# A change to a kernel

A Trainium2 kernel in raw Bass. Each change is traced through the code before it is run; then its result is given, and at the end why.

## The inputs

From the reference program:

~~~python
D_MODEL = 1024
BATCH = 1
SEQ = 512
DEPTH = 2
DEC_BATCH = 8
DEC_SEQ = 8
PAST_LEN = 4096
PAGE_SIZE = 128
EPS = 1e-6
NEG_BIG = -1e30
D_PLE = 256
GROUP_WIDTH = D_MODEL // 4
A_HEADS = 4
A_DK = GROUP_WIDTH // A_HEADS
A_DV = GROUP_WIDTH // A_HEADS
A_WIDTH = A_HEADS * A_DV
A_CHUNK = 16
B_HEADS = 4
B_DK = GROUP_WIDTH // B_HEADS
B_DV = GROUP_WIDTH // B_HEADS
B_WIDTH = B_HEADS * B_DV
B_QKV = 2 * B_HEADS * B_DK + B_WIDTH
B_CONV = 4
B_CHUNK = 64
C_WIDTH = GROUP_WIDTH
C_CONV = 31
D_GROUPS = 4
D_WIDTH = GROUP_WIDTH
D_GC = D_WIDTH // D_GROUPS
POOL_WINDOWS = (2, 4, 8, 16)
POOL_BUF = 15
MIX_WIDTH = A_WIDTH + B_WIDTH + C_WIDTH + D_WIDTH
IN_SIZES = (A_HEADS * A_DK, A_HEADS * A_DK, A_WIDTH, A_WIDTH, B_QKV, B_WIDTH, B_HEADS, B_HEADS, 2 * C_WIDTH, D_WIDTH)
IN_COLS = 2 * A_HEADS * A_DK + 2 * A_WIDTH + B_QKV + B_WIDTH + 2 * B_HEADS + 2 * C_WIDTH + D_WIDTH
PEER_HEADS = 8
PEER_NKEYS = 128
PEER_N = PEER_NKEYS * PEER_NKEYS
PEER_DKEY = 128
PEER_TOPK = 16
~~~

The reference program's inputs, by name, type and shape:

~~~text
x_prompt: float32 [1, 512, 1024]
x_sample: float32 [8, 8, 1024]
state_hgrn: float32 [2, 8, 4, 64, 64]
state_gdn: float32 [2, 8, 4, 64, 64]
state_gdn_conv: float32 [2, 8, 3, 768]
state_conf_conv: float32 [2, 8, 30, 256]
state_pool: float32 [2, 8, 15, 256]
p_prompt: float32 [2, 1, 512, 256]
p_sample: float32 [2, 8, 8, 256]
norm_mix: float32 [2, 1024]
w_in: float32 [2, 1024, 2824]
hgrn_lb_logits: float32 [2, 256]
hgrn_norm: float32 [2, 256]
gdn_conv_w: float32 [2, 4, 768]
gdn_a_log: float32 [2, 4]
gdn_dt_bias: float32 [2, 4]
gdn_norm: float32 [2, 64]
conf_dw_w: float32 [2, 31, 256]
conf_dw_b: float32 [2, 256]
conf_ln_g: float32 [2, 256]
conf_ln_b: float32 [2, 256]
pool_w: float32 [2, 4, 64, 64]
pool_scale: float32 [2, 256]
w_out: float32 [2, 1024, 1024]
norm_ffn: float32 [2, 1024]
peer_wq: float32 [2, 1024, 1024]
peer_keys: float32 [2, 8, 2, 128, 64]
peer_u: float32 [2, 16384, 1024]
peer_v: float32 [2, 16384, 1024]
norm_ple: float32 [2, 1024]
ple_gate_w: float32 [2, 1024, 1024]
ple_proj_w: float32 [2, 256, 1024]
norm_final: float32 [1024]
~~~

## The kernel

This version passes the check below. Parts that the changes do not touch are left out, as marked.

~~~python
from contextlib import ExitStack
import numpy as np
import concourse.bass as bass
from concourse import mybir
F32 = mybir.dt.float32
F32R = mybir.dt.float32r
U32 = mybir.dt.uint32
ALU = mybir.AluOpType
ACT = mybir.ActivationFunctionType
AX = mybir.AxisListType.X
D = 1024
KT = D // 128
# ... lines 13 to 17 left out
TOK = SEQ + SAM
# ... lines 19 to 78 left out
TMPW = 13271
# ... lines 80 to 83 left out
FM = ["ca0", "cb0", "ca1", "cb1", "p0", "p1", "f0", "f1", "q0", "q1",
      "k0", "k1", "k2", "k3", "k4", "k5", "ga0", "ga1", "gb0", "gb1"]
FM_FIRST = 10
NFM = len(FM)
TMW = 256 + 8
NWF = 3
# ... lines 90 to 118 left out
    at, parts, n = {}, [], 0
    for name, a in put.items():
        a = np.asarray(a, np.float32)
        at[name] = (n, a.shape[1])
# ... lines 123 to 138 left out
class Engine:
    def __init__(self, eng, name, counts):
        self.eng, self.name, self.counts, self.waited = eng, name, counts, {}
    def wait_ge(self, sem, value):
        if value > self.waited.get(id(sem), 0):
            self.waited[id(sem)] = value
            self.eng.wait_ge(sem, value)
    def did(self, ins, *label):
        self.counts.up(self.name, 1, label)
    def sent(self, name, ins, *label):
        self.counts.up(name, 16, label)
def trunk(nc, din, dout, gates_dram, gelus_dram, known):
# ... lines 151 to 156 left out
    def sem(name):
        if name not in sems:
            sems[name] = ctx.enter_context(nc.semaphore(name))
        return sems[name]
    def at(*label):
        return 1 if known is None else known["marks"][label][1]
    def made(*label):
        return (sem("pe_done"), 1) if known is None else (sem(known["marks"][label][0]), at(*label))
    def count(name):
        return counts.now.get(name, 0)
    CAT, _ = constants()
    CONSTW = sum(w for _, w in CAT.values())
    place = {}
    def memory(scope, name, size, kind=F32):
        place.update(tensor=scope.enter_context(nc.sbuf_tensor(name, [128, size], kind)), at=0, size=size)
    PS = ctx.enter_context(nc.psum_tensor("banks", [128, 8, 512], F32))
    def region(*shape):
        n = int(np.prod(shape))
        a = place["tensor"][:, place["at"]:place["at"] + n]
        place["at"] += n
        assert place["at"] <= place["size"], (place["at"], place["size"])
        if len(shape) == 2:
            return a.rearrange("p (a b) -> p a b", a=shape[0])
        if len(shape) == 3:
            return a.rearrange("p (a b c) -> p a b c", a=shape[0], b=shape[1])
        if len(shape) == 4:
            return a.rearrange("p (a b c d) -> p a b c d", a=shape[0], b=shape[1], c=shape[2])
        return a
    memory(ctx, "kept", NT * D + CONSTW + PARW + 16 + 12)
# ... lines 186 to 191 left out
    memory(phase_n, "normed", 2 * D)
# ... lines 193 to 198 left out
    memory(phase_x, "x", KT * TOK)
# ... lines 200 to 214 left out
    phase = ExitStack()
    memory(phase, "mixers", MIXW)
    MIXT = region(KT, TOK)
    WFbase = place["at"]
    WF = region(NWF, D)
    WT = region(KT, TMW)
    Wbase = place["at"]
# ... lines 222 to 228 left out
    place["at"] = Wbase + KT * D
# ... lines 230 to 232 left out
    VT = region(NT, 256)
    BA = region(NT, 8)
    TMP = place["at"]
    CU = region(2, CW + NB * CWS)
    CS = region(2, TOK)
    CY = region(2, TOK)
    PX = region(2, PW + NB * PWS)
    PA = region(2, PW + NB * PWS)
    PB = region(2, PW + NB * PWS)
    XH_AT = TMP + TMPW - KT * TOK
    assert place["at"] <= XH_AT
    place["at"] = TMP
    KLOW = region(2, TOK)
    EE = region(2, TOK)
    QP = region(2, 2, TOK)
    KDT = region(2, 256)
    XC = region(6, TOK)
# ... lines 250 to 255 stand in the diff
    ST = region(4, 4, 128)
    assert place["at"] <= 4 * TOK
    place["at"] = WFbase
    DQ = region(NT, 4, 128)
    RH1 = region(NT, 4, 64)
    RH2 = region(NT, 4, 64)
    KDEC = region(NT, 4, 64)
    QDT = region(NT, 2, 128)
    GSP = region(2, 2, 128)
    XI = region(NT, 4, 128)
    W2T = region(NT, 2, 128)
    UU = region(2, 4, 64)
    GSQ = region(2, 128)
    GRT = region(2, 128)
    GON = region(2, 128)
    place["at"] = TMP + TMPW - KT * D
    WO = region(KT, D)
# ... lines 273 to 281 left out
    assert XH_AT <= TMP + 9815 and place["at"] <= TMP + TMPW
# ... lines 283 to 288 left out
    phase.close()
    phase = ExitStack()
    part = ExitStack()
    memory(part, "peer_scores", UNION)
    QT = region(HEADS, TOK)
    WQ = region(NWF, D)
# ... lines 295 to 308 left out
    memory(phase, "peer_gates", UNION)
# ... lines 310 to 317 left out
    memory(phase, "peer_x_parts", 2 * KT * TOK, F32R)
    XR = region(2, KT, TOK)
    memory(phase, "u_parts", 4 * D, F32R)
    UR = region(2, 2, D)
    stage_size = 4 * D + 2 * DW + 2 * 256 + 3 * PW3 + 4 * SLOTS + 4 * GSLOTS
    memory(phase, "u_stage", stage_size)
# ... lines 324 to 338 left out
    phase.close()
    phase = ExitStack()
    memory(phase, "ple_gap", UNION)
    SG = region(2, D)
    TP = region(2, D)
    memory(phase, "ple", KT * D + 2 * D + 2 * TOK + D)
# ... lines 345 to 348 left out
    phase.close()
    phase_x.close()
    phase = ExitStack()
    memory(phase, "gated_parts", NVB * 2 * PW3, F32R)
    HR = region(NVB, 2, PW3)
    memory(phase, "gated", NVB * PW3)
    GE = region(NVB, PW3)
    memory(phase, "v_parts", NVB * 2 * D, F32R)
    VR = region(NVB, 2, D)
    memory(phase, "v_stage", NVB * D)
# ... lines 359 to 361 left out
    phase.close()
    phase_n.close()
    phase = ExitStack()
    memory(phase, "high_n", 2 * D, F32R)
    HIGH_N = region(2, D)
    memory(phase, "parts_a", KT * TOK, F32R)
    PARTS_A = region(4, D)
    memory(phase, "high_c", UNION, F32R)
    place["at"] = HEADS * TOK
    HIGH_C = region(2, D)
    memory(phase, "x_parts_gap", 2 * KT * TOK)
    memory(phase, "u_raw", 4 * D)
    RAW_U = region(2, 2, D)
    memory(phase, "low_s", stage_size, F32R)
    LOW_S = region(2, D)
    place["at"] = ud_at
    PARTS_D = region(2, D)
    phase.close()
    phase = ExitStack()
# ... lines 381 to 387 stand in the diff
    place["at"] = NWF * D
    HIGH_WT = region(2, D)
    memory(phase, "zq_kf_gap", 2 * 2 * TOK)
    memory(phase, "high_la", 2 * 2 * TOK, F32R)
    HIGH_LA = region(D)
    place["at"] = 0
    WTH = region(KT, TMW)
    memory(phase, "lf_gap", 2 * TOK)
    memory(phase, "high_el", 2 * 2 * TOK, F32R)
# ... lines 397 to 410 stand in the diff
    par_at, n = {}, 0
    for name, w in PARAMS:
        par_at[name] = (n, w)
        n += w
    def par(name):
        o, w = par_at[name]
        return PAR[:, o:o + w]
    ident, ones = const("ident"), const("ones")
    member_s = const("same_s").rearrange("p (b w) -> p b w", w=NS)[:, :, 0]
    def tiles_columns(c0, w):
        return ((128, c0, c0 + 4 * w), (SAM, c0 + 4 * w, c0 + 5 * w))
    LOGA, BETA, QKR, QKI, EG, EKD, GPB, NEG_G, EB, LNB = 0, 60, 80, 120, 160, 180, 200, 220, 240, 260
    MEMB, TOTP, TOTS = 280, 320, 328
    def small(i, c0, w=4, R=None):
        return GSM[0:R or ROWS[i], c0 + w * i:c0 + w * i + w]
    HEADS_AT = ((), (0,), (1,), (2,), (3,), (SAMPLE,), ())
    LEVEL_TILES = [[i for i in range(NT) if l < LEVELS[i == SAMPLE]] for l in range(7)]
# ... lines 428 to 437 left out
        fills["order"].append(label)
        fills["banks"][label] = b
        fills["n"] += 1
        return PS[:, b, :]
    def bank(*label):
        return PS[:, 0 if known is None else known["banks"][label], :]
    pe_done, act_done, dve_done, pool_done = sem("pe_done"), sem("act_done"), sem("dve_done"), sem("pool_done")
    d_u = [sem(f"u_loaded{i}") for i in range(11)]
    u_hi, u_low, u_low_dve = sem("u_hi"), sem("u_low"), sem("u_low_dve")
    u_done, u_gelu, nat_done, nat_gelu = sem("u_done"), sem("u_gelu"), sem("nat_done"), sem("nat_gelu")
    d_gelu = [sem(f"gelu_stored{i}") for i in range(2)]
    d_nat = [sem(f"natural_stored{i}") for i in range(2)]
    d_gate = [sem(f"gates_stored{i}") for i in range(2)]
    oh_chosen, oh_ready, scattered, gates_copied = sem("oh_chosen"), sem("oh_ready"), sem("scattered"), sem("gates_copied")
    d_v = [sem(f"v_loaded{i}") for i in range(NVB)]
    d_ge = [sem(f"gelu_loaded{i}") for i in range(NVB)]
# ... lines 454 to 463 stand in the diff
    d_weight = [sem(f"weights_gathered{c}") for c in range(GSLOTS // CHUNK)]
    PAIR_RAW = [UA[:, 2:4], UD, US, RAW_U[:, :, 1]]
    PAIR_PARTS = [(PARTS_A[:, 0:2], PARTS_A[:, 2:4]), (HIGH_N, PARTS_D), (HIGH_C, LOW_S), (UR[:, :, 0], UR[:, :, 1])]
    LATE_RAW = [XN[:, 1], US[:, 0], US[:, 1]]
    LATE_PARTS = [(PARTS_D[:, 0], PARTS_D[:, 1]), (UR[:, 0, 0], UR[:, 0, 1]), (UR[:, 1, 0], UR[:, 1, 1])]
    def u_place(n):
        if n < NKEYS:
            slot = n // 2 % 4
            high, low = PAIR_PARTS[slot]
            return PAIR_RAW[slot][:, n % 2], high[:, n % 2], low[:, n % 2]
        q = n - NKEYS
        return LATE_RAW[q % 3], LATE_PARTS[q % 3][0], LATE_PARTS[q % 3][1]
    def u_loaded(L, n):
        if n < NKEYS:
            return d_u[n % 8], 16 * (NKEYS // 8 * L + n // 8 + 1)
        q = n - NKEYS
# ... lines 480 to 516 left out
    def unit_banks(u):
        l, c, T = unit_of(u)
        return 3 if l is None else 2 if T == TOK else 1
# ... lines 520 to 540 left out
            return [here]
        return [here, (halo_s(t, c, width, halo_w, step), bank_s(b), slice(SEQ, TOK), True)]
    def bc(ap, axis, n):
        u = ap.unsqueeze(axis)
        shape = list(u.shape)
        shape[axis] = n
        return u.broadcast_to(shape)
    block = ctx.enter_context(nc.Block())
    @block.sync
    def _(eng):
        sp = Engine(eng, "sp_done", counts)
        def load_params(L):
            sp.sent("params_loaded", eng.dma_start(PAR, din["params"][L]).then_inc(sem("params_loaded"), 16), "params", L)
        for i in range(NT - 1):
            sp.sent(f"h{i}_loaded", eng.dma_start(H[:, i, :], din["x_prompt"][COL[i]:COL[i] + 128, :]).then_inc(sem(f"h{i}_loaded"), 16), "x", i)
            if i == 0:
                load_params(0)
# ... lines 558 to 564 stand in the diff
                load_params(L)
            load_wf(L, 0)
            load_wf(L, 1)
            sp.sent("wt_loaded", eng.dma_start(WT, din["w_tm"][L]).then_inc(sem("wt_loaded"), 16), "wt", L)
            load_wf(L, 2)
        for L in range(DEPTH):
            if L == 0:
                first_weights(0)
            else:
# ... lines 574 to 580 stand in the diff
                        sp.sent(f"cu{c}_loaded", eng.dma_start(CU[:, c, CW:].rearrange("p (b w) -> p b w", b=NB)[:, :, 0:CCONV - 1], din["s_conf"][L, :, c]).then_inc(sem(f"cu{c}_loaded"), 16), "cu", L, c)
                        sp.sent(f"px{c}_loaded", eng.dma_start(PX[:, c, PW:].rearrange("p (b w) -> p b w", b=NB)[:, :, 0:POOLB], din["s_pool"][L, :, c]).then_inc(sem(f"px{c}_loaded"), 16), "px", L, c)
                    for c in range(6):
                        sp.sent(f"qr{c}_loaded", eng.dma_start(QR[:, c, QW:].rearrange("p (b w) -> p b w", b=NB)[:, :, 0:BCONV - 1], din["s_qkv"][L, :, c]).then_inc(sem(f"qr{c}_loaded"), 16), "qr", L, c)
            sp.wait_ge(pe_done, at("filled", "xt", 3 * L, NT - 1, 1))
            sp.sent("hs_loaded", eng.dma_start(HS[:, :, :, :], din["s_hgrn"][L]).then_inc(sem("hs_loaded"), 16), "hs", L)
            for c in range(2):
                sp.wait_ge(dve_done, at("cu_ready", L, c))
                sp.wait_ge(sem(f"cu{c}_loaded"), at("cu", L, c))
                sp.sent("conf_stored", eng.dma_start(dout["conf_p"][L, :, c], CU[:, c, SEQ:CW]).then_inc(sem("conf_stored"), 16))
                sp.sent("conf_stored", eng.dma_start(dout["conf_s"][L, :, c], CU[:, c, CW:].rearrange("p (b w) -> p b w", b=NB)[:, :, NS:CWS]).then_inc(sem("conf_stored"), 16), "conf_out", L, c)
            for c in range(2):
                sp.wait_ge(dve_done, at("px_ready", L, c))
                sp.wait_ge(sem(f"px{c}_loaded"), at("px", L, c))
# ... lines 595 to 602 stand in the diff
                sp.sent("qkv_stored", eng.dma_start(dout["qkv_p"][L, :, c], QR[:, c, SEQ:QW]).then_inc(sem("qkv_stored"), 16))
                sp.sent("qkv_stored", eng.dma_start(dout["qkv_s"][L, :, c], QR[:, c, QW:].rearrange("p (b w) -> p b w", b=NB)[:, :, NS:QWS]).then_inc(sem("qkv_stored"), 16), "qkv_out", L, c)
            sp.wait_ge(pe_done, at("w_in", L))
            sp.sent("gs_loaded", eng.dma_start(GS[:, :, :, :], din["s_gdn"][L]).then_inc(sem("gs_loaded"), 16), "gs", L)
            sp.wait_ge(dve_done, at("hs_prompt", L))
            for hh in range(2):
                r = slice(64 * hh, 64 * hh + 64)
                sp.sent("hs_p_stored", eng.dma_start(dout["hgrn_p"][L, r], HSP[r, 4, :, r]).then_inc(sem("hs_p_stored"), 16), *(("hs_out", L) if hh else ()))
            sp.wait_ge(dve_done, at("hs_sample", L))
            sp.sent("hs_s_stored", eng.dma_start(dout["hgrn_s"][L], HS[:, :, :, :]).then_inc(sem("hs_s_stored"), 16), "hs2_out", L)
            sp.wait_ge(dve_done, at("gs_sample", L))
            sp.sent("gs_s_stored", eng.dma_start(dout["gdn_s"][L], GS[:, :, :, :]).then_inc(sem("gs_s_stored"), 16), "gs2_out", L)
            sp.wait_ge(pe_done, at("levels", L))
            for k in (0, 4, 6, 2):
                sp.sent(f"wo{k}_loaded", eng.dma_start(WO[:, k:k + 2, :], din["w_out"][L, :, k:k + 2]).then_inc(sem(f"wo{k}_loaded"), 16), "wo", L, k)
            sp.wait_ge(dve_done, at("gs_prompt", L))
            for hh in range(2):
                r = slice(64 * hh, 64 * hh + 64)
                sp.sent("gs_p_stored", eng.dma_start(dout["gdn_p"][L, r], GSP[r, 0, :, r]).then_inc(sem("gs_p_stored"), 16), *(("gs_out", L) if hh else ()))
            sp.wait_ge(pe_done, at("filled", "go", L, SAMPLE - 1))
            for j in range(KT):
                if j >= NWF:
                    sp.wait_ge(dve_done, at("wq_low", L, j - NWF))
                sp.sent(f"wf{j % NWF}_loaded", eng.dma_start(WQ[:, j % NWF, :], din["peer_wq"][L, j]).then_inc(sem(f"wf{j % NWF}_loaded"), 16), "wqload", L, j)
                if j == 0:
                    sp.sent("keys_loaded", eng.dma_start(KEYS, din["peer_keys"][L]).then_inc(sem("keys_loaded"), 16), "keys", L)
            def load_u(n):
                if n < NKEYS:
# ... lines 631 to 633 left out
                    elif p == 0:
                        sp.wait_ge(dve_done, at("xr", L))
                    elif p == 1:
                        sp.wait_ge(pe_done, at("filled", "xt", 3 * L + 1, NT - 1, 1))
                    elif p == 2:
# ... lines 639 to 649 left out
                eng.dma_start(u_place(n)[0], din["peer_ut"][L, row]).then_inc(u_loaded(L, n)[0], 16)
# ... lines 651 to 662 left out
            for j in range(NKEYS):
# ... lines 664 to 667 left out
                eng.dma_start(VS[:, s, :], din["peer_v"][L, j]).then_inc(d_v[s], 16)
# ... lines 669 to 681 left out
                if j >= 16 and j % 8 == 0 and (j - 16) // 8 < KT:
                    k = (j - 16) // 8
                    sp.wait_ge(u_done, NKEYS * (L + 1))
                    sp.sent(f"wg{k}_loaded", eng.dma_start(WG[:, k, 0:512], din["ple_gate"][L, :, k, 0:512]).then_inc(sem(f"wg{k}_loaded"), 16), "wg", L, k)
                if j == 90:
                    sp.sent("wp_loaded", eng.dma_start(WP, din["ple_proj"][L]).then_inc(sem("wp_loaded"), 16), "wp", L)
                if j == 100:
                    sp.sent("pt_loaded", eng.dma_start(PT, din["p_t"][L]).then_inc(sem("pt_loaded"), 16), "pt", L)
            sp.sent("wg_late", eng.dma_start(WG[:, :, 512:1024], din["ple_gate"][L, :, :, 512:1024]).then_inc(sem("wg_late"), 16), "wg_late", L)
            if L + 1 < DEPTH:
                first_weights(L + 1)
            else:
                sp.sent("gf_loaded", eng.dma_start(GF, din["norm_final"]).then_inc(sem("gf_loaded"), 16), "gf")
        for i in range(NT):
            sp.wait_ge(dve_done, at("y", i))
            dst = dout["y_prompt"][COL[i]:COL[i] + 128, :] if i < SAMPLE else dout["y_sample"]
            sp.sent(f"y{i % 2}_stored", eng.dma_start(dst, XN[0:ROWS[i], i % 2, :]).then_inc(sem(f"y{i % 2}_stored"), 16), "y_out", i)
# ... lines 699 to 701 left out
    def _(eng):
        pe = Engine(eng, "pe_done", counts)
        mm = eng.matmul
        PARTS = ((0, 0), (1, 0), (0, 1))
        def row_tiles_change(ins):
            pe.did(ins.then_inc(pe_done, 1))
            pe.wait_ge(pe_done, count("pe_done"))
        def turn(u, i):
            R = ROWS[i]
            pe.wait_ge(dve_done, at("xn", u, i))
            if u == 0 and i == 0:
                pe.wait_ge(sem("const_loaded"), at("consts"))
            for half in range(2):
                pe.wait_ge(*bank_free())
                b = fill("xt", u, i, half).rearrange("p (k r) -> p k r", k=4)
                for k in range(4):
                    ins = eng.transpose(b[:, k, 0:R], XN[0:R, i % 2, (4 * half + k) * 128:(4 * half + k + 1) * 128],
# ... lines 719 to 725 stand in the diff
            for i in range(3) if part == "p" else range(NT):
                pe.wait_ge(*made("x_low", L, i))
            pe.wait_ge(*bank_free())
            b = fill("z", L, j, part)
            for k in range(KT):
# ... lines 731 to 737 stand in the diff
            if part == "s":
                counts.same(("fm", L, j), ("filled", "z", L, j, "s"))
        def feature_tile(L, j):
            feature_half(L, j, "p")
            feature_half(L, j, "s")
        def head_norm(L, i, kind, SQ):
            R = ROWS[i]
            pe.wait_ge(act_done, at(kind + "_sq", L, i))
            if kind == "g":
                b = bank("go", L, i).rearrange("p (c r) -> p c r", c=4)[:, 2:4]
            else:
                pe.wait_ge(*bank_free())
                b = fill("h_ms", L, i).rearrange("p (c r) -> p c r", c=4)
            for c in range(2):
                ins = mm(b[:, c, 0:R], const("halves"), SQ[:, c, 0:R], start=True, stop=True)
            pe.did(ins.then_inc(pe_done, 1), "filled", kind + "_ms", L, i)
        for L in range(DEPTH):
# ... lines 755 to 762 left out
            for j in range(2, FM_FIRST):
# ... lines 764 to 793 left out
            def pair_scores(u):
                l, c, T = unit_of(u)
                left = KF if l is None else KLOW
                if l is None:
# ... lines 798 to 853 left out
            def head_sums(i):
# ... lines 855 to 859 left out
                elif i:
# ... lines 861 to 876 left out
                elif i:
# ... lines 878 to 908 left out
            feature_tile(L, FM_FIRST)
            over_channels("cmean", CY)
            pool_out()
            feature_tile(L, FM_FIRST + 1)
            over_channels("cvar", CQ)
            feature_tile(L, FM_FIRST + 2)
            for p in range(HUNITS // 2):
                if FM_FIRST + 3 + p < NFM:
                    feature_tile(L, FM_FIRST + 3 + p)
# ... lines 918 to 923 left out
            counts.same(("w_in", L), ("fm", L, NFM - 1))
# ... lines 925 to 1104 left out
            def projected_first(i, half):
# ... lines 1106 to 1111 left out
                for k in (0, 1, 4, 5, 6, 7):
                    if k % 2 == 0:
                        pe.wait_ge(sem(f"wo{k}_loaded"), at("wo", L, k))
# ... lines 1115 to 1330 left out
            for k in range(KT):
                pe.wait_ge(sem(f"wg{k}_loaded"), at("wg", L, k))
# ... lines 1333 to 1376 left out
    def _(eng):
        act = Engine(eng, "act_done", counts)
        A = eng.activation
        def rms(u, i):
# ... lines 1381 to 1387 left out
            elif u and u % 3 == 0:
# ... lines 1389 to 1391 left out
            act.did(A(SS[0:R, 5 + i:6 + i], SS[0:R, i:i + 1], ACT.Sqrt, scale=1.0 / D, bias=const("eps")[0:R]).then_inc(act_done, 1), "rms", u, i)
        def copy_out(label, dst, src_part, func=ACT.Copy, **kw):
# ... lines 1394 to 1396 left out
        def head_squares(L, i):
# ... lines 1398 to 1401 left out
            act.did(A(HO[:, i, :, 0:R], b[:, 0:2, 0:R], ACT.Copy).then_inc(act_done, 1))
            act.did(A(HSQ[:, i, :, 0:R], b[:, 0:2, 0:R], ACT.Square).then_inc(act_done, 1), "drained", "ho", L, i)
            counts.same(("h_sq", L, i), ("drained", "ho", L, i))
        def head_roots(L, i):
# ... lines 1406 to 1410 left out
            act.did(A(HRT[:, :, 0:R], b[:, 0:2, 0:R], ACT.Sqrt, scale=1.0 / 64, bias=const("eps")).then_inc(act_done, 1), "drained", "h_ms", L, i)
        def take(L, j):
# ... lines 1413 to 1417 left out
            for part in "ps":
# ... lines 1419 to 1425 left out
                elif kind == "p":
                    for dst, piece, _, last in padded_parts(part, PX, c, PW, POOLB, PWS, b):
                        act.did(A(dst, piece, ACT.Copy).then_inc(act_done, 1), *(("drained",) + label if last else ()))
                elif kind == "k":
                    for dst, piece, _, last in padded_parts(part, QR, c, QW, BCONV - 1, QWS, b):
                        act.did(A(dst, piece, ACT.Copy).then_inc(act_done, 1), *(("drained",) + label if last else ()))
                elif kind == "f":
                    act.did(A(pick(LF), src, ACT.Sigmoid).then_inc(act_done, 1))
                    act.did(A(pick(KF), src, ACT.Sigmoid, scale=-1.0).then_inc(act_done, 1), "drained", *label)
                elif kind == "ga":
                    act.did(A(pick(GA), src, ACT.Sigmoid).then_inc(act_done, 1), "drained", *label)
                elif kind == "q":
                    act.did(A(pick(ZQ), src, ACT.Silu).then_inc(act_done, 1), "drained", *label)
                elif kind == "gb":
                    act.did(A(pick(GB), src, ACT.Silu).then_inc(act_done, 1), "drained", *label)
        def x_high(L, i):
# ... lines 1442 to 1456 stand in the diff
                for i in range(3):
# ... lines 1458 to 1476 stand in the diff
                    act.wait_ge(act_done, at("wt_high", L))
                    act.did(A(WTL, WTH.bitcast(F32), ACT.Copy, scale=-1.0).then_inc(act_done, 1), "wt_negated", L)
            for i in range(NT):
                R = ROWS[i]
                act.wait_ge(pe_done, at("filled", "zt", L, i))
                b = bank("zt", L, i)
                act.did(A(VT[0:R, i, :], b[0:R, 0:256], ACT.Copy).then_inc(act_done, 1))
                act.did(A(BA[0:R, i, :], b[0:R, 256:264], ACT.Copy).then_inc(act_done, 1), "drained", "zt", L, i)
            counts.same(("vt", L), ("drained", "zt", L, NT - 1))
            act.wait_ge(dve_done, at("hf", L))
            act.did(A(LF[:, :, :], LF[:, :, :], ACT.Ln).then_inc(act_done, 1), "hlog", L)
            act.did(A(GSM[:, 40:44], par("alog"), ACT.Exp).then_inc(act_done, 1), "ealog", L)
# ... lines 1489 to 1495 stand in the diff
                for part, c0, c1 in (("p", 0, SEQ), ("s", SEQ, TOK)):
                    act.wait_ge(pe_done, at("filled", "py", L, c, part))
                    b = bank("py", L, c, part)
# ... lines 1499 to 1505 stand in the diff
            act.did(A(KD[:, :, :], KD[:, :, :], ACT.Exp).then_inc(act_done, 1), "hkde", L)
            for part, c0, c1 in (("p", 0, SEQ), ("s", SEQ, TOK)):
                act.wait_ge(pe_done, at("filled", "cvar", L, part))
                b = bank("cvar", L, part)
                act.did(A(CQ[:, 0, c0:c1], b[:, 0:c1 - c0], ACT.Sqrt, scale=1.0 / 256, bias=const("eps")).then_inc(act_done, 1), "drained", "cvar", L, part)
            act.wait_ge(dve_done, at("cyn", L))
            for c in range(2):
                act.did(A(MIXT[:, 4 + c, :], CY[:, c, :], ACT.Silu, scale=par("cgain")[:, c:c + 1],
                          bias=par("cshift")[:, c:c + 1]).then_inc(act_done, 1), *(("cout", L) if c == 1 else ()))
            act.wait_ge(dve_done, at("dte1", L))
            act.did(A(GSM[:, 20:40], GSM[:, 20:40], ACT.Ln).then_inc(act_done, 1), "dtl", L)
            act.did(A(GSM[:, BETA:BETA + 20].rearrange("p (i h) -> p i h", i=NT), BA[:, :, 0:4], ACT.Sigmoid).then_inc(act_done, 1), "beta", L)
            act.wait_ge(pool_done, at("q_zero", L))
            for c in range(2):
                for hh in range(2):
                    r = slice(64 * hh, 64 * hh + 64)
                    act.did(A(QP[r, c, hh, :], ZQ[r, c, :], ACT.Copy).then_inc(act_done, 1), *(("q_plain", L, c) if hh else ()))
            def unit_exp(u):
                l, c, T = unit_of(u)
                act.wait_ge(dve_done, at("e_in", L, u))
                v = halves(EE[:, u % 2], l, T)
                act.did(A(v[:, :, 0, :], v[:, :, 0, :], ACT.Exp, scale=-1.0).then_inc(act_done, 1))
                act.did(A(v[:, :, 1, :], v[:, :, 1, :], ACT.Exp).then_inc(act_done, 1), "e", L, u)
            def turned_out(i):
                R = ROWS[i]
                act.wait_ge(pe_done, at("filled", "kdt", L, i))
                b = bank("kdt", L, i)
                if i >= 2:
# ... lines 1534 to 1544 stand in the diff
                if p == HUNITS // 2 - 2:
                    act.wait_ge(pe_done, at("filled", "gg", L))
                    b = bank("gg", L)
                    for R, c0, c1 in tiles_columns(0, 4):
                        act.did(A(GSM[0:R, EG + c0:EG + c1], b[0:R, c0:c1], ACT.Exp).then_inc(act_done, 1), *(("eg", L) if c0 else ()))
                    act.did(A(GSM[:, TOTP:TOTP + 24], b[:, 64:88], ACT.Exp).then_inc(act_done, 1), "tot", L)
                if p == 0:
                    act.wait_ge(dve_done, at("betac", L))
                    act.did(A(GSM[:, LNB:LNB + 20], GSM[:, LNB:LNB + 20], ACT.Ln).then_inc(act_done, 1), "lnb", L)
            turned_out(0)
            for c in range(6):
                act.wait_ge(dve_done, at("qr_ready", L, c))
                act.did(A(XC[:, c, :], XC[:, c, :], ACT.Silu).then_inc(act_done, 1), "xc", L, c)
                if c == 0:
                    turned_out(1)
            counts.same(("xc", L), ("xc", L, 5))
            act.wait_ge(pe_done, at("filled", "ss", L))
# ... lines 1562 to 1580 left out
            def keys_turned(i):
                R = ROWS[i]
                for part, n in ((0, 4), (1, 2)):
# ... lines 1584 to 1588 left out
                    act.did(A(dst[:, :, 0:R], b[:, 0:n, 0:R], ACT.Copy).then_inc(act_done, 1), "drained", "qkt", L, i, part)
# ... lines 1590 to 1596 left out
            def decayed_keys(i):
# ... lines 1598 to 1600 left out
                act.did(A(W2T[:, i, :, 0:R], b[:, 0:2, 0:R], ACT.Copy, scale=-1.0).then_inc(act_done, 1), "drained", "w2", L, i)
            def sample_step(l):
                if l == 3:
                    decayed_keys(SAMPLE)
                if l == 4:
# ... lines 1606 to 1608 left out
                    act.did(A(UT[:, :, 0:SAM], b[:, 0:2, 0:SAM], ACT.Copy).then_inc(act_done, 1), "drained", "ut", L, SAMPLE)
# ... lines 1610 to 1621 left out
            def roots(i):
# ... lines 1623 to 1627 left out
                act.did(A(GRT[:, :, 0:R], b[:, 0:2, 0:R], ACT.Sqrt, scale=1.0 / 64, bias=const("eps")).then_inc(act_done, 1), "drained", "g_ms", L, i)
            for l in range(7):
                for i in LEVEL_TILES[l]:
                    if l:
                        R, n = ROWS[i], LEVEL_AT[l, i]
                        if l >= 2:
                            act.wait_ge(pe_done, at("filled", "tt", L, i, l))
                            b = bank("tt", L, i, l).rearrange("p (h t) -> p h t", h=4)
                            act.did(A(TI[0:R, i, :, 0:R], b[0:R, :, 0:R], ACT.Copy).then_inc(act_done, 1), "drained", "tt", L, i, l)
# ... lines 1637 to 1642 left out
                        act.did(A(PI[0:R, n % RING, :, 0:R], b[0:R, :, 0:R], ACT.Copy).then_inc(act_done, 1), "drained", "pi", L, i, l)
# ... lines 1644 to 1654 left out
            def wq_high(j):
                if j >= 2:
                    act.wait_ge(pe_done, at("filled", "qt", L, j - 2, "s"))
                act.wait_ge(sem(f"wf{j % NWF}_loaded"), at("wqload", L, j))
                act.did(A(UR[:, j % 2, 0, :], WQ[:, j % NWF, :], ACT.Copy).then_inc(act_done, 1), "wq_high", L, j)
            def xr_high(i):
                cols = slice(COL[i], COL[i] + ROWS[i])
                act.wait_ge(dve_done, at("drained", "xt", 3 * L + 1, i, 1))
                act.did(A(XR[:, 0, :, cols], XT[:, :, cols], ACT.Copy).then_inc(act_done, 1), "xr_high", L, i)
            def queries(j, part):
# ... lines 1665 to 1667 left out
                act.did(A(QT[:, j, c0:c1], b[:, 0:c1 - c0], ACT.Copy).then_inc(act_done, 1), "drained", "qt", L, j, part)
            def high_u(n):
# ... lines 1670 to 1678 left out
                raw, high, _ = u_place(n)
                A(high, raw, ACT.Copy).then_inc(u_hi, 1)
# ... lines 1681 to 1693 left out
            for j in range(2, KT):
# ... lines 1695 to 1697 left out
                elif j == KT - 2:
# ... lines 1699 to 1704 left out
            def scores(pos):
# ... lines 1706 to 1708 left out
                if i == SPLIT:
                    for p in range(2):
# ... lines 1711 to 1713 left out
                        act.did(A(dst[:, :, p, :], b.rearrange("p (h n) -> p h n", h=4), ACT.Copy).then_inc(act_done, 1), "drained", "sc", L, i, p)
                    return
                for g in range(4):
# ... lines 1717 to 1719 left out
                    act.did(A(dst[:, 4 * (g // 2):4 * (g // 2) + 4, g % 2, :],
                              b.rearrange("p (h n) -> p h n", h=4), ACT.Copy).then_inc(act_done, 1), "drained", "sc", L, i, g)
# ... lines 1722 to 1729 left out
            def natural_pair(p):
# ... lines 1731 to 1737 left out
                elif p + 3 == PAIRS:
# ... lines 1739 to 1752 left out
            for pos, i in enumerate(TILES):
# ... lines 1754 to 1760 left out
                if i in SPREAD:
                    act.wait_ge(pe_done, at("filled", "it", L, i))
                    b = bank("it", L, i).rearrange("p (c r) -> p c r", c=4)
                    act.did(A(IT[:, :, COL[i] - DENSE0:COL[i] - DENSE0 + ACROSS[i]], b[:, 0:3, 0:ACROSS[i]], ACT.Copy).then_inc(act_done, 1), "drained", "it", L, i)
# ... lines 1765 to 1774 left out
            for u in range(UNITS):
# ... lines 1776 to 1778 left out
                for q in range(2):
                    act.wait_ge(scattered, 2 * (UNITS * L + u) + q + 1)
                    c = 8 * m + 4 * q
                    A(GBUF[:, b % 2, :, c:c + 4], PS[:, 4 + (u % 2) * 2 + q, :].rearrange("p (t i) -> p i t", t=4),
                      ACT.Copy).then_inc(gates_copied, 1)
                for q in rows_of_unit(u):
                    later_row(q)
            def v_row(j):
# ... lines 1787 to 1790 left out
                A(VR[:, s, 0, :], VS[:, s, :], ACT.Copy).then_inc(v_hi, 1)
                act.wait_ge(gated, n + 1)
                A(HR[:, s, 0, :], GE[:, s, :], ACT.Copy).then_inc(h_hi, 1)
# ... lines 1794 to 1827 left out
            if L + 1 < DEPTH:
                x_high(L + 1, 0)
                wf_high(L + 1, 0)
            sigmoid(3, 1)
            rms(3 * L + 3, 3)
            if L + 1 < DEPTH:
                x_high(L + 1, 1)
                wf_high(L + 1, 1)
            sigmoid(SAMPLE, 0)
            if L + 1 < DEPTH:
                x_high(L + 1, 2)
            sigmoid(SAMPLE, 1)
            rms(3 * L + 3, SAMPLE)
            if L + 1 < DEPTH:
                x_high(L + 1, 3)
    @block.gpsimd
    def _(eng):
# ... lines 1845 to 1851 stand in the diff
                wf_low(L, 1)
                pool.wait_ge(dve_done, at("ple_done", L - 1))
            for c in range(2):
                pool.did(eng.memset(CU[:, c, 0:CCONV - 1], 0.0).then_inc(pool_done, 1))
                pool.did(eng.memset(PX[:, c, 0:POOLB], 0.0).then_inc(pool_done, 1))
            for c in range(6):
                pool.did(eng.memset(QR[:, c, 0:BCONV - 1], 0.0).then_inc(pool_done, 1))
            pool.wait_ge(pool_done, count("pool_done"))
# ... lines 1860 to 1868 stand in the diff
                        eng.dma_start(WTL[:, ks], din["w_tm"][L, :, ks].bitcast(F32R), accum_op=ALU.add).then_inc(d_wtlow, 16)
            pool.wait_ge(act_done, at("cout", L))
            pool.wait_ge(act_done, at("pout", L))
            pool.wait_ge(sem("conf_stored"), at("conf_out", L, 1))
            pool.wait_ge(sem("pool_stored"), at("pool_out", L, 1))
            pool.did(eng.memset(QP, 0.0).then_inc(pool_done, 1), "q_zero", L)
            pool.did(eng.memset(KLOW, 0.0).then_inc(pool_done, 1))
# ... lines 1876 to 1883 stand in the diff
                else:
                    pool.wait_ge(pe_done, at("filled", "hsc", L, u - 2, unit_banks(u - 2) - 1))
                pool.did(eng.tensor_tensor(halves(KLOW[:, c], l, T)[:, :, 0, :], halves(KF[:, c], l, T)[:, :, 0, :],
                                           halves(EE[:, u % 2], l, T)[:, :, 0, :], ALU.mult).then_inc(pool_done, 1), "k_low", L, u)
            pool.wait_ge(pe_done, at("w_in", L))
            for c in range(2):
                pool.wait_ge(act_done, at("xc", L, c))
                pool.did(eng.tensor_tensor(SQX[:, c, :], XC[:, c, :], XC[:, c, :], ALU.mult).then_inc(pool_done, 1), "sqx", L, c)
            pool.wait_ge(act_done, at("vt", L))
            pool.wait_ge(pe_done, at("filled", "hsc", L, HUNITS - 1, 0))
            for h in range(4):
                pool.did(eng.tensor_tensor(VM[0:SAM, h], bc(VT[0:SAM, SAMPLE, h * 64:(h + 1) * 64], 1, NB),
                                           bc(member_s[0:SAM], 2, 64), ALU.mult).then_inc(pool_done, 1), *(("vm", L) if h == 3 else ()))
            pool.wait_ge(dve_done, at("loga", L))
            pool.wait_ge(dve_done, at("logrows", L))
            def log_rows(i):
                R = ROWS[i]
# ... lines 1901 to 1930 left out
            def low_u(n):
                pool.wait_ge(u_hi, LOADS * L + n + 1)
                raw, high, low = u_place(n)
                eng.tensor_tensor(low, raw, high.bitcast(F32), ALU.subtract).then_inc(u_low, 1)
            def gather_row(t):
# ... lines 1936 to 1938 left out
                eng.indirect_dma_start(out=GU[:, t % 4, :], out_offset=None,
                                       in_=din["peer_v"].rearrange("l i j d -> (l i j) d"),
# ... lines 1941 to 1987 left out
    def _(eng):
        dve = Engine(eng, "dve_done", counts)
        TT, TS, STT = eng.tensor_tensor, eng.tensor_scalar, eng.scalar_tensor_tensor
        def scale(u, i):
# ... lines 1992 to 2035 left out
        for L in range(DEPTH):
            if L == 0:
                for i in range(NT):
                    scale(0, i)
# ... lines 2040 to 2075 left out
            for c in range(2):
                dve.wait_ge(sem(f"cu{c}_loaded"), at("cu", L, c))
# ... lines 2078 to 2090 left out
            for c in range(2):
                for part in "ps":
                    dve.wait_ge(act_done, at("drained", "z", L, FM.index(f"p{c}"), part))
                dve.wait_ge(sem(f"px{c}_loaded"), at("px", L, c))
# ... lines 2095 to 2194 left out
            def chosen(u):
                l, c, T = unit_of(u)
                if l is not None:
# ... lines 2198 to 2223 left out
            def conv(c):
                for part in "ps":
                    dve.wait_ge(act_done, at("drained", "z", L, FM.index(f"k{c}"), part))
                dve.wait_ge(sem(f"qr{c}_loaded"), at("qr", L, c))
# ... lines 2228 to 2406 left out
            def wq_low(j):
                dve.wait_ge(act_done, at("wq_high", L, j))
                dve.did(TT(UR[:, j % 2, 1, :], WQ[:, j % NWF, :], UR[:, j % 2, 0, :].bitcast(F32), ALU.subtract).then_inc(dve_done, 1),
# ... lines 2410 to 2419 left out
            for i in range(NT):
# ... lines 2421 to 2426 left out
                scale(3 * L + 1, i)
# ... lines 2428 to 2434 left out
            for pos, i in enumerate(TILES):
# ... lines 2436 to 2509 left out
                elif i == GATHER:
# ... lines 2511 to 2534 left out
            def low_u(q):
                dve.wait_ge(u_hi, LOADS * L + NKEYS + q + 1)
                raw, high, low = u_place(NKEYS + q)
                TT(low, raw, high.bitcast(F32), ALU.subtract).then_inc(u_low_dve, 1)
# ... lines 2539 to 2577 left out
            for j in range(NKEYS):
# ... lines 2579 to 2595 left out
                if j == TURN_ROW - 4:
                    scale(3 * L + 2, GATHER)
# ... lines 2598 to 2615 left out
            scale(3 * L + 2, 1)
# ... lines 2617 to 2627 left out
            def next_scale(i):
                if L + 1 < DEPTH:
                    scale(3 * L + 3, i)
# ... lines 2631 to 2647 left out
            scale(3 * L + 2, 2)
# ... lines 2649 to 2662 left out
            scale(3 * L + 2, 3)
            scale(3 * L + 2, SAMPLE)
# ... lines 2665 to 2681 left out
            counts.same(("ple_done", L), ("h", 3 * L + 3, NT - 1))
# ... lines 2683 to 2688 left out
def inputs_laid_out(x):
# ... lines 2690 to 2702 left out
    a["w_fm"] = f(np.stack(tiles, 1))
# ... lines 2704 to 2739 left out
def declared(nc, shapes):
    din = {k: nc.dram_tensor(k, v, F32, kind="ExternalInput").ap() for k, v in shapes.items()}
# ... lines 2742 to 2744 left out
    return din, dout, gates, gelus
# ... lines 2746 to 2755 left out
    sp = lambda s: s.reshape(DEPTH, 2, 64, 2, 1, 64).transpose(0, 4, 3, 1, 2, 5).reshape(DEPTH, 1, 4, 64, 64)
# ... lines 2757 to 2762 left out
~~~

## The check

Each version is built for the chip and then run in the instruction-level simulator with its race detector on. The run must end, and the outputs must be finite and agree with the reference within bounds. A version can fail by a data race, a semaphore race, a deadlock, NaN or inf, wrong values, a read of memory that it has not written, or a refusal by the build. The simulator fills memory that was never written with NaN and refuses most reads of bytes that still belong to an earlier tile. The race detector takes semaphore waits and drains, with what follows from them, as order. Queue order serves between TensorE's matmuls and transposes, except in the row-tile case below; on another engine it does not order a compute instruction's write after an earlier compute instruction's read, whatever the distance. It also counts as data races, when nothing orders them, two engines on one PSUM bank and 32-partition quadrant, reads included; two matmuls from different row tiles of one tiling mode into one bank and quadrant; and two Pool instructions in which different Q7 cores both read or both write the same 16 partitions, the cores being counted from each operand's start partition. A wait on an engine's compute instruction covers its earlier compute instructions. Most reads of SBUF or PSUM bytes last written under another tensor's name are refused, padding included.

## Change 1, to the kernel above

~~~diff
--- before.py
+++ after.py
@@ -250,6 +250,8 @@
     assert place["at"] <= XH_AT
     place["at"] = TMP + 2560
     VM = region(4, NB, 64)
+    place["at"] = 4 * TOK
+    WF3 = region(D)
     place["at"] = 0
     CQ = region(2, TOK)
     place["at"] = 0
@@ -381,7 +383,10 @@
     memory(phase, "normed_gap", 2 * D)
     memory(phase, "x_low", KT * TOK, F32R)
     XL = region(KT, TOK)
-    memory(phase, "mixed_gap", WFbase)
+    memory(phase, "mixed_gap", 4 * TOK)
+    memory(phase, "w3_parts", D, F32R)
+    W3L = region(D)
+    memory(phase, "mixed_rest", WFbase - 4 * TOK - D)
     memory(phase, "w_parts", NWF * D + KT * TMW, F32R)
     WFL = region(NWF, D)
     WTL = region(KT, TMW)
@@ -397,14 +402,21 @@
     HIGH_EL = region(D)
     place["at"] = 2 * TOK
     HIGH_GA = region(D)
-    memory(phase, "mixers_gap", XH_AT - (Wbase + 7 * 2 * TOK))
+    memory(phase, "ga_gb_gap", KT * D - 7 * 2 * TOK)
+    memory(phase, "high_gb", 2 * TOK, F32R)
+    HIGH_GB = region(D)
+    memory(phase, "mixers_gap", XH_AT - (Wbase + KT * D + 2 * TOK))
     memory(phase, "x_high", KT * TOK, F32R)
     XH = region(KT, TOK)
     phase.close()
-    def wf_high_at(j):
-        if j >= FM_FIRST + 2:
-            return HIGH_WT[:, j % 2]
-        return HIGH_EL if j % 2 == 0 else HIGH_LA if j < 4 else HIGH_GA
+    RAW_SLOT = [j % 4 if j < FM_FIRST + 2 else (j - FM_FIRST - 2) % 3 for j in range(NFM)]
+    RAW_SLOT_USER = [max([i for i in range(j) if RAW_SLOT[i] == RAW_SLOT[j]], default=None) for j in range(NFM)]
+    HIGH_AT = [HIGH_EL, HIGH_LA] + [(HIGH_GB, HIGH_EL, HIGH_GA)[(j - 2) % 3] for j in range(2, FM_FIRST + 2)]
+    HIGH_AT += [HIGH_WT[:, 0], HIGH_GA, HIGH_GB] + [(HIGH_WT[:, 0], HIGH_WT[:, 1], HIGH_GB)[j % 3] for j in range(5)]
+    def wf_raw(j):
+        return WF3 if RAW_SLOT[j] == 3 else WF[:, RAW_SLOT[j], :]
+    def wf_low_at(j):
+        return W3L if RAW_SLOT[j] == 3 else WFL[:, RAW_SLOT[j], :]
     def const(name):
         o, w = CAT[name]
         return CONST[:, o:o + w]
@@ -454,10 +466,10 @@
     d_gt = [sem(f"gates_loaded{i}") for i in range(2)]
     v_hi, v_low, h_hi, h_low = sem("v_hi"), sem("v_low"), sem("h_hi"), sem("h_low")
     gated, v_done = sem("gated"), sem("v_done")
-    d_wlow = [sem(f"wf{i}_low_added") for i in range(NWF)]
+    d_wlow = [sem(f"wf{i}_low_added") for i in range(4)]
     d_wtlow = sem("wt_low_added")
     def wf_lows(L, j):
-        return len(range(j % NWF, NFM, NWF)) * L + j // NWF + 1
+        return RAW_SLOT.count(RAW_SLOT[j]) * L + RAW_SLOT[:j + 1].count(RAW_SLOT[j])
     d_row = [sem(f"row_gathered{i}") for i in range(4)]
     row_used = sem("row_used")
     d_picked = [sem(f"picked_gathered{c}") for c in range(SLOTS // PCHUNK)]
@@ -558,7 +570,10 @@
                 sp.sent("const_loaded", eng.dma_start(CONST, din["consts"]).then_inc(sem("const_loaded"), 16), "consts")
         sp.sent("h4_loaded", eng.dma_start(H[0:SAM, SAMPLE, :], din["x_sample"]).then_inc(sem("h4_loaded"), 16), "x", SAMPLE)
         def load_wf(L, j):
-            sp.sent(f"wf{j % NWF}_loaded", eng.dma_start(WF[:, j % NWF, :], din["w_fm"][L, j]).then_inc(sem(f"wf{j % NWF}_loaded"), 16), "wf", L, j)
+            loaded = f"wf{RAW_SLOT[j]}_loaded"
+            if RAW_SLOT_USER[j] is not None:
+                sp.wait_ge(pe_done, at("fm", L, RAW_SLOT_USER[j]))
+            sp.sent(loaded, eng.dma_start(wf_raw(j), din["w_fm"][L, j]).then_inc(sem(loaded), 16), "wf", L, j)
         def first_weights(L):
             if L:
                 sp.wait_ge(dve_done, at("drained", "xt", 3 * L - 1, NT - 1, 1))
@@ -574,7 +589,6 @@
                 sp.wait_ge(dve_done, at("ple_done", L - 1))
             for j in range(2, FM_FIRST + NWF):
                 if j >= NWF:
-                    sp.wait_ge(pe_done, at("fm", L, j - NWF))
                     load_wf(L, j)
                 if j == 2:
                     for c in range(2):
@@ -595,8 +609,7 @@
                 sp.sent("pool_stored", eng.dma_start(dout["pool_p"][L, :, c], PX[:, c, SEQ:PW]).then_inc(sem("pool_stored"), 16))
                 sp.sent("pool_stored", eng.dma_start(dout["pool_s"][L, :, c], PX[:, c, PW:].rearrange("p (b w) -> p b w", b=NB)[:, :, NS:PWS]).then_inc(sem("pool_stored"), 16), "pool_out", L, c)
             for j in range(FM_FIRST + NWF, NFM):
-                sp.wait_ge(pe_done, at("fm", L, j - NWF))
-                sp.sent(f"wf{j % NWF}_loaded", eng.dma_start(WF[:, j % NWF, :], din["w_fm"][L, j]).then_inc(sem(f"wf{j % NWF}_loaded"), 16), "wf", L, j)
+                load_wf(L, j)
             for c in range(6):
                 sp.wait_ge(dve_done, at("qr_ready", L, c))
                 sp.wait_ge(sem(f"qr{c}_loaded"), at("qr", L, c))
@@ -719,7 +732,7 @@
                                         ident[0:R, 0:R])
                 pe.did(ins.then_inc(pe_done, 1), "filled", "xt", u, i, half)
         def feature_half(L, j, part):
-            high, low = wf_high_at(j), WFL[:, j % NWF, :]
+            high, low = HIGH_AT[j], wf_low_at(j)
             if part == "p":
                 pe.wait_ge(act_done, at("wf_high", L, j))
             c0, c1 = (0, HALF) if part == "p" else (HALF, TOK)
@@ -731,7 +744,7 @@
                 mm(b[:, 0:c1 - c0], high[:, k * 128:(k + 1) * 128], XH[:, k, c0:c1], start=(k == 0), stop=False)
             for k in range(KT):
                 mm(b[:, 0:c1 - c0], high[:, k * 128:(k + 1) * 128], XL[:, k, c0:c1], start=False, stop=False)
-            pe.wait_ge(d_wlow[j % NWF], 16 * wf_lows(L, j))
+            pe.wait_ge(d_wlow[RAW_SLOT[j]], 16 * wf_lows(L, j))
             for k in range(KT):
                 ins = mm(b[:, 0:c1 - c0], low[:, k * 128:(k + 1) * 128], XH[:, k, c0:c1], start=False, stop=(k == KT - 1))
             pe.did(ins.then_inc(pe_done, 1), "filled", "z", L, j, part)
@@ -1442,15 +1455,20 @@
             cols = slice(COL[i], COL[i] + ROWS[i])
             act.wait_ge(dve_done, at("drained", "xt", 3 * L, i, 1))
             act.did(A(XH[:, :, cols], XT[:, :, cols], ACT.Copy).then_inc(act_done, 1), "x_high", L, i)
-        def wf_high(L, j):
+        def wf_high(L, j, split=False):
             if j >= NFM:
                 return
-            if j >= 2:
-                act.wait_ge(pe_done, at("fm", L, j - 2))
-            act.wait_ge(sem(f"wf{j % NWF}_loaded"), at("wf", L, j))
-            act.did(A(wf_high_at(j), WF[:, j % NWF, :], ACT.Copy).then_inc(act_done, 1), "wf_high", L, j)
+            if j >= 3:
+                act.wait_ge(pe_done, at("fm", L, j - 3))
+            elif j == 2 and L:
+                act.wait_ge(dve_done, at("ple_done", L - 1))
+            act.wait_ge(sem(f"wf{RAW_SLOT[j]}_loaded"), at("wf", L, j))
+            act.did(A(HIGH_AT[j], wf_raw(j), ACT.Copy).then_inc(act_done, 1), "wf_high", L, j)
+            if not split:
+                wf_negated(L, j)
+        def wf_negated(L, j):
             act.wait_ge(act_done, at("wf_high", L, j))
-            act.did(A(WFL[:, j % NWF, :], wf_high_at(j).bitcast(F32), ACT.Copy, scale=-1.0).then_inc(act_done, 1), "wf_negated", L, j)
+            act.did(A(wf_low_at(j), HIGH_AT[j].bitcast(F32), ACT.Copy, scale=-1.0).then_inc(act_done, 1), "wf_negated", L, j)
         act.wait_ge(sem("const_loaded"), at("consts"))
         for L in range(DEPTH):
             if L == 0:
@@ -1458,19 +1476,21 @@
                     rms(0, i)
                 x_high(0, 0)
                 rms(0, 3)
-                wf_high(0, 0)
                 x_high(0, 1)
                 rms(0, SAMPLE)
+                wf_high(0, 0, split=True)
                 x_high(0, 2)
+                wf_negated(0, 0)
                 wf_high(0, 1)
                 x_high(0, 3)
             x_high(L, SAMPLE)
+            wf_high(L, 2)
             if L:
                 act.wait_ge(dve_done, at("lbx", L))
                 act.did(A(LBV[:, 6:10], LBV[:, 6:10], ACT.Exp).then_inc(act_done, 1), "lbe", L)
             for j in range(FM_FIRST):
                 take(L, j)
-                wf_high(L, j + 2)
+                wf_high(L, j + 3)
                 if j == 4:
                     act.wait_ge(sem("wt_loaded"), at("wt", L))
                     act.did(A(WTH, WT, ACT.Copy).then_inc(act_done, 1), "wt_high", L)
@@ -1489,7 +1509,7 @@
             act.wait_ge(dve_done, at("dtx", L))
             act.did(A(GSM[:, 20:40], GSM[:, 20:40], ACT.Exp).then_inc(act_done, 1), "dte", L)
             take(L, FM_FIRST)
-            wf_high(L, FM_FIRST + 2)
+            wf_high(L, FM_FIRST + 3)
             act.wait_ge(dve_done, at("cyc", L))
             act.did(A(CQ[:, :, :], CY[:, :, :], ACT.Square).then_inc(act_done, 1), "cvar_in", L)
             for c in range(2):
@@ -1499,7 +1519,7 @@
                     act.did(A(MIXT[:, 6 + c, c0:c1], b[:, 0:c1 - c0], ACT.Copy, scale=par("pscale")[:, c:c + 1]).then_inc(act_done, 1), "drained", "py", L, c, part)
             counts.same(("pout", L), ("drained", "py", L, 1, "s"))
             take(L, FM_FIRST + 1)
-            wf_high(L, FM_FIRST + 3)
+            wf_high(L, FM_FIRST + 4)
             act.wait_ge(dve_done, at("hla", L))
             act.did(A(EL[:, :, :], LA[:, :, :], ACT.Exp).then_inc(act_done, 1), "hel", L)
             act.wait_ge(dve_done, at("hdl", L))
@@ -1534,11 +1554,11 @@
                     act.wait_ge(pe_done, at("filled", "hu", L, i - 2))
                 act.did(A(KDT[0:R, i % 2, :], b[0:R, 0:256], ACT.Copy).then_inc(act_done, 1), "drained", "kdt", L, i)
             take(L, FM_FIRST + 2)
-            wf_high(L, FM_FIRST + 4)
+            wf_high(L, FM_FIRST + 5)
             for p in range(HUNITS // 2):
                 if FM_FIRST + 3 + p < NFM:
                     take(L, FM_FIRST + 3 + p)
-                    wf_high(L, FM_FIRST + 5 + p)
+                    wf_high(L, FM_FIRST + 6 + p)
                 if p < HUNITS // 2 - 1:
                     unit_exp(2 * p + 2)
                     unit_exp(2 * p + 3)
@@ -1845,7 +1865,7 @@
         pool = Engine(eng, "pool_done", counts)
         def wf_low(L, j):
             pool.wait_ge(act_done, at("wf_negated", L, j))
-            eng.dma_start(WFL[:, j % NWF, :], din["w_fm"][L, j].bitcast(F32R), accum_op=ALU.add).then_inc(d_wlow[j % NWF], 16)
+            eng.dma_start(wf_low_at(j), din["w_fm"][L, j].bitcast(F32R), accum_op=ALU.add).then_inc(d_wlow[RAW_SLOT[j]], 16)
         for L in range(DEPTH):
             if L:
                 wf_low(L, 0)
@@ -1860,9 +1880,9 @@
             pool.did(eng.memset(BA[64:128, SAMPLE, :], 0.0).then_inc(pool_done, 1), "halos", L)
             pool.wait_ge(sem("const_loaded"), at("consts"))
             pool.wait_ge(pool_done, at("halos", L))
-            for j in range(0 if L == 0 else 2, FM_FIRST + 4):
+            for j in range(0 if L == 0 else 2, FM_FIRST + 5):
                 wf_low(L, j)
-                if j == 6:
+                if j == 7:
                     pool.wait_ge(act_done, at("wt_negated", L))
                     for k in (0, KT // 2):
                         ks = slice(k, k + KT // 2)
@@ -1876,8 +1896,8 @@
             pool.wait_ge(pool_done, count("pool_done"))
             for u in range(2, HUNITS):
                 l, c, T = unit_of(u)
-                if u % 2 == 0 and FM_FIRST + 3 + u // 2 < NFM:
-                    wf_low(L, FM_FIRST + 3 + u // 2)
+                if u % 2 == 0 and FM_FIRST + 4 + u // 2 < NFM:
+                    wf_low(L, FM_FIRST + 4 + u // 2)
                 pool.wait_ge(act_done, at("e", L, u))
                 if u < 4:
                     pool.wait_ge(dve_done, at("hk", L))
~~~

### Trace

1. Hunks in order.
- a. New `WF3 = region(D)` at offset `4 * TOK` of "mixers".
- b. The alias phase gets "w3_parts" (`W3L`) after a gap of `4 * TOK`, then "mixed_rest".
- c. New "high_gb" (`HIGH_GB`); new tables `RAW_SLOT`, `RAW_SLOT_USER`, `HIGH_AT`; `wf_raw`, `wf_low_at`.
- d. `d_wlow` grows to four semaphores; `wf_lows` counts by slot.
- e. `load_wf` uses `wf{RAW_SLOT[j]}_loaded` and waits `fm` of the slot's previous user; two sync loops lose their own waits.
- f. `feature_half` reads `HIGH_AT[j]`, `wf_low_at(j)`, waits `d_wlow[RAW_SLOT[j]]`.
- g. `wf_high` waits `fm j-3`, or `ple_done` for j=2; `wf_negated` is split off; calls run one tile further ahead.
- h. Pool `wf_low` runs one tile further ahead; the `WTL` accumulate moves from j=6 to j=7.

2. Addresses. TOK = 512+64 = 576, so `4 * TOK` = 2304. `WF3` covers 2304..3327 of "mixers", inside `MIXT` (0..4607). `MIXT[:, 4]` is 2304..2879, `MIXT[:, 5]` is 2880..3455, `MIXT[:, 6]` starts at 3456. `W3L` is the same bytes under the name "w3_parts"; the gaps add to 2304+1024+1280 = 4608 = WFbase. For `HIGH_GB`: after "high_el" the cursor is Wbase + (4+4+2+4)·576 = Wbase+8064 = `7*2*TOK`; the gap is 8192−8064 = 128, so `HIGH_GB` starts at Wbase+`KT*D`, with 1152 reserved. The total to XH_AT is unchanged, so no space grows.

3. Tables. `RAW_SLOT` for j=0..11 is 0,1,2,3,0,1,2,3,0,1,2,3 and for j=12..19 is 0,1,2,0,1,2,0,1. Users: 4→0, 7→3, 11→7, 12→8, 13→9, 14→10, 15→12, 19→16. `HIGH_AT`: 0 EL, 1 LA, 2 GB, 3 EL, 4 GA, 5 GB, 6 EL, 7 GA, 8 GB, 9 EL, 10 GA, 11 GB, 12 WT0, 13 GA, 14 GB, 15 WT0, 16 WT1, 17 GB, 18 WT0, 19 WT1. Twenty entries. Each repeat lies exactly three tiles back, which `act.wait_ge(pe_done, at("fm", L, j - 3))` covers.

4. Does a raw load overwrite a low part still being read? Load j waits `fm` of its user, after TensorE's last `low` matmul. Loads 0..3 have no user. Load 3 at L=0 hits fresh bytes; at L=1 it follows `sp.wait_ge(dve_done, at("ple_done", L - 1))`, long after the output projection read `MIXT`. Name chain for slot 3: DMA writes `WF3` ("mixers"), `wf_high` reads it, `wf_negated` writes `W3L` after waiting `wf_high`, the Pool DMA accumulates after `wf_negated`, TensorE reads after `d_wlow[3]`. Every read finds its own name.

5. Semaphore values. Slot 0 has 6 users, slot 1 has 6, slot 2 has 5, slot 3 has 3. `wf_lows(0,12)` = 4, `wf_lows(1,3)` = 3+1 = 4, `wf_lows(1,19)` = 12. One accumulate is in flight per slot, since the next needs a load that waits `fm`. Pool covers j up to 14 in the first loop, then u=2,4,…,10 give 15..19; the old code needed u=12 for tile 19, so the loop reaches u=10.

6. Does `WF3` collide with `MIXT[:, 4+c]` or the scratch at 0? `cout` writes `MIXT[:, 4 + c, :]` after `take(L, FM_FIRST + 1)`, which drains bank `z` 11; TensorE filled it after reading `W3L` for tile 11, the last slot-3 user. The wait inside `take` is left out, but its source is that bank. `CQ` covers 0..1151 and `ST` is held by `assert place["at"] <= 4 * TOK`. No overlap remains open.

7. `HIGH_GB`. By name and size it aliases `GB`, the region placed at `Wbase + KT * D` (its line is left out). Its last reader is tile 17. `GB` is written by `take` of gb0 and gb1, j=18,19, whose banks fill after `fm 17`. For j=2 at L=1 the write waits `ple_done`; at L=0 nothing precedes. Closed by program order on TensorE plus the drain wait.

8. `HIGH_GA` starts at `2 * TOK` inside "high_el", the region after `EL`. Tile 13 is its last reader; `GA` is written at `take` 16 (ga0), whose banks fill after `fm 15`. `wf_high 13` waits `fm 10`, its previous user. Some of the lines defining that region's other users are left out; the printed ones write nothing there earlier in the layer.

9. `HIGH_EL` and `HIGH_LA`. Last EL reader is tile 9, where it was tile 10; `A(EL, LA, Exp)` comes after `take 11`. `HIGH_LA` is now read only by tile 1, so `WTH` at j=4 follows `take 4`. `wf_high 4` lost its `fm 2` wait and writes GA, first use in the layer, after `x_high(L, SAMPLE)` and the `ple_done` wait in `wf_high 2`.

10. `HIGH_WT` aliases `WT`/`WTL`, which the token-major matmuls read. Its first write is `wf_high 12`, now issued after `take 9` and before ScalarE's wait for `filled zt`. Is the write ordered after those reads? It waits `fm 9`, and load 12 waits `fm 8`. Previously it came after the `zt` drains. The position of the `zt` matmuls lies in the left-out lines 755 to 793; the loop `for j in range(2, FM_FIRST)` starts at line 763, and its body is not printed. What the printed code gives: `wt_negated` comes at j=4, the Pool accumulate was at j=6, just after `wf_low 6` (ScalarE step 4), and the change moves it to j=7 to keep it at step 4. This early timing fits `zt` matmuls issued inside that loop, before tile 9 ends, in which case `fm 9` covers them; the Trainium skill, page PSUM, states that matmuls complete in program order. If they follow tile 9, the write to WT0 is unordered with their reads of `WTL`. The printed lines do not show the fault.

11. Deadlock. ScalarE step j: `take j`, then `wf_high j+3` needs `fm j` and load j+3, which waits `fm j−1` up to j+3=14. Load 13 sits after the `conf` and `pool` stores, which need `cu_ready` and `px_ready`, from tiles 0..5. Load 15 waits `fm 12`; `wf_high 15` follows `take 12`. Pool: `wf_low 14` needs `wf_negated 14`, issued after `take 11` and before `cout`, which Pool waits for next. Pool at u=2 needs `wf_negated 15`, before `unit_exp(2)`; TensorE needs `wf_low 15` at p=2, and `k_low` follows `e`. At L=1, `wf_high 2` waits `ple_done`, which the end-of-layer ScalarE work has fed. With the split at L=0, `x_high(0, 2)` comes before `wf_negated 0`, and TensorE waits `d_wlow[0]` only before the low matmuls. No cycle appears.

12. Legality. New ScalarE copies have the shapes and dtypes of the old: [128,1024], F32R out. The accumulate stays on the Pool queue, as the Trainium skill, page DMA, requires.

13. Weighing. Addresses, names, counts and the wait graph close. The riskiest new access is `wf_high 12` writing `HIGH_WT[:, 0]` over `WTL`; it is closed by `act.wait_ge(pe_done, at("fm", L, j - 3))` provided the `zt` matmuls precede the end of tile 9, which is unseen. A data race is the possible fault; none is shown. The forecast is a pass.

Verdict before the run: it passes the check (chance of passing: 57 in 100).

### Result

The version failed with a data race.

~~~text
RaceCondition: Single-core race (core 0)
WRITE(w_parts) without proper synchronization with prior op READ(w_parts) which is PE instruction #522, but this WRITE is only synchronized with PE instructions through #520.
Prior Instruction I-3064 :  PE Matmult out=[dt.float32@banks_set+3072:[[4096, 128], [1, 264]]] in=[dt.float32r@w_parts_set+3072:[[5184, 128], [1, 264]], dt.float32r@x_high_set:[[4608, 128], [1, 128]]] start_tensor_calc=False stop_tensor_calc=False tile_size=(128, 128) tile_position=(0, 0) 
Current Instruction I-26243 : ACT Activation wait:S[wf0_loaded]>=64 out=[dt.float32r@w_parts_set+3072:[[5184, 128], [1, 1024]]] in=[dt.float32@mixers_set+4608:[[37345, 128], [1, 1024]], 0, 1, 0] func=ActivationFunctionType.Copy  update:S[act_done]++1
~~~

## Trying a fix

Step 10 found it. `wf0_loaded>=64` marks tile 12; offset 3072 is `HIGH_WT[:, 0]` over `WTL`. Forty transposes plus twenty 24-matmul halves make 520, so `fm 9` stops before read #522, a 264-column `zt` matmul. The write must follow the `zt` waits.

~~~diff
--- before.py
+++ after.py
@@ -1491,5 +1491,6 @@
             for j in range(FM_FIRST):
                 take(L, j)
-                wf_high(L, j + 3)
+                if j + 3 < FM_FIRST + 2:
+                    wf_high(L, j + 3)
                 if j == 4:
                     act.wait_ge(sem("wt_loaded"), at("wt", L))
@@ -1504,4 +1505,5 @@
                 act.did(A(BA[0:R, i, :], b[0:R, 256:264], ACT.Copy).then_inc(act_done, 1), "drained", "zt", L, i)
             counts.same(("vt", L), ("drained", "zt", L, NT - 1))
+            wf_high(L, FM_FIRST + 2)
             act.wait_ge(dve_done, at("hf", L))
             act.did(A(LF[:, :, :], LF[:, :, :], ACT.Ln).then_inc(act_done, 1), "hlog", L)
~~~

ScalarE now waits for every `zt` fill before it issues `wf_high 12`, so all reads of `WTL` precede the write. Bank draining keeps its order, tile 12 is still prepared once and before tile 13, and Pool and TensorE need it only later. No space or semaphore total changes. The remaining risk is a second fault in the left-out users of `GB`, `GA` or `MIXT`, which the first one may have hidden. Chance of passing: 82 in 100.

The patched version passed the check.

The run confirms that placing `wf_high 12` after the `zt` waits removes the race; nothing was run on a chip. The patch cures the fault. The message itself gives the 520; its split into 40 and 480 rests on left-out TensorE lines holding no further matmul before tile 9 ends, which no run checked alone. Tile 12 loses its early place in the loop, though it still precedes `take(L, FM_FIRST)`, and the other tiles keep their lead.

## Why change 1 failed

The rule is the check's: queue order does not place a ScalarE write after a TensorE read, so a wait, or an order that follows from one, must. Before the change, `wf_high(L, FM_FIRST + 2)` came after `act.wait_ge(pe_done, at("filled", "zt", L, i))`, and those waits protected `WTL`.

The Trainium skill, page "Trainium Architecture — The Big Picture", states that engines synchronize only through semaphores, so on a chip the copy could overwrite `WTL` before it is read and corrupt `VT` and `BA` (not run).

The trace in hindsight. Step 10 found the pair, then let it go: "This early timing fits `zt` matmuls issued inside that loop, before tile 9 ends". That was assumed from when `WTL` is prepared, which gives only the earliest time it can be read, not the latest. Step 13 then called the access "closed" on this unseen condition. Its statement that the wait graph closes was false for this pair.

The TensorE lines are left out, but the printed code pointed the other way. ScalarE drains `zt` only after all ten `take` calls of the loop, which suggests those banks fill after tile 9. The old `wf_high_at` turned to `HIGH_WT` exactly at `j >= FM_FIRST + 2`, the first call after the `zt` waits. Nothing printed tied `fm 9` to the reads of `WTL`; that favoured a forecast of failure by a data race. The slot tables, addresses and semaphore counts of steps 2, 3 and 5 recount correctly, and the patched version showed no second fault.

To carry over. When a prefetch is moved one step earlier and its target aliases another buffer, list the waits it now jumps over. If one of them was the wait on that buffer's last reader, treat the write as unordered until a remaining wait is shown to come after that reader.
